# A change to a kernel

A Trainium2 kernel in raw Bass. Each change is traced through the code before it is run; then its result is given, and at the end why.

## The inputs

From the reference program:

~~~python
D_MODEL = 1024
BATCH = 1
SEQ = 2048
DEPTH = 1
D_MIX = D_MODEL
D_POOL = D_MIX // 2
POOL_WINDOWS = (2, 4, 8, 16)
N_POOL_GROUPS = len(POOL_WINDOWS)
POOL_GROUP = D_POOL // N_POOL_GROUPS
D_CONV = D_MIX - D_POOL
CONV_WIDTH = 3
D_PROJ = D_POOL + 3 * D_CONV
N_EXPERTS = 16
N_EXPERT_GROUPS = 4
EXPERTS_PER_GROUP = N_EXPERTS // N_EXPERT_GROUPS
TOP_K = 2
D_EXPERT = D_MODEL // 2
EXPERT_BLOCK = 128
ALPHA = float((2 * DEPTH) ** 0.25)
BETA = float((8 * DEPTH) ** -0.25)
LN_EPS = 1e-5
kernel_name = "hybrid_pool_conv_grouped_moe_deepnorm"
_drawn_inputs = setup_inputs
def setup_inputs(seed: int = 0) -> dict:
    key = jax.random.key(seed)
    ks = jax.random.split(key, 20)
    f32 = jnp.float32
    nrm = lambda k, shape: jax.random.normal(k, shape, f32)
    return {
        "x": nrm(ks[0], (BATCH, SEQ, D_MODEL)),
        "ln_in_g": 1.0 + 0.02 * nrm(ks[1], (D_MODEL,)),
        "ln_in_b": 0.02 * nrm(ks[2], (D_MODEL,)),
        "w_in": nrm(ks[3], (DEPTH, D_MODEL, D_PROJ)) * D_MODEL ** -0.5,
        "pool_w": nrm(ks[4], (DEPTH, N_POOL_GROUPS, POOL_GROUP, POOL_GROUP)) * POOL_GROUP ** -0.5,
        "pool_scale": 1.0 + 0.1 * nrm(ks[5], (DEPTH, D_POOL)),
        "conv_w": nrm(ks[6], (DEPTH, CONV_WIDTH, D_CONV)) * CONV_WIDTH ** -0.5,
        "conv_b": 0.02 * nrm(ks[7], (DEPTH, D_CONV)),
        "w_out": nrm(ks[8], (DEPTH, D_MIX, D_MODEL)) * (D_MIX ** -0.5 * BETA),
        "ln1_g": 1.0 + 0.02 * nrm(ks[9], (DEPTH, D_MODEL)),
        "ln1_b": 0.02 * nrm(ks[10], (DEPTH, D_MODEL)),
        "w_router": nrm(ks[11], (D_MODEL, N_EXPERTS)) * D_MODEL ** -0.5,
        "router_bias": 0.01 * nrm(ks[12], (N_EXPERTS,)),
        "exp_w1": nrm(ks[13], (DEPTH, N_EXPERTS, D_MODEL, D_EXPERT)) * D_MODEL ** -0.5,
        "exp_w3": nrm(ks[14], (DEPTH, N_EXPERTS, D_MODEL, D_EXPERT)) * D_MODEL ** -0.5,
        "exp_w2": nrm(ks[15], (DEPTH, N_EXPERTS, D_EXPERT, D_MODEL)) * (D_EXPERT ** -0.5 * BETA),
        "ln2_g": 1.0 + 0.02 * nrm(ks[16], (DEPTH, D_MODEL)),
        "ln2_b": 0.02 * nrm(ks[17], (DEPTH, D_MODEL)),
    }
def setup_inputs(seed=0):
    import zlib
    import numpy as np
    out = dict(_drawn_inputs(seed))
    spreads = {}
    factors = {}
    for name, (base, spread) in spreads.items():
        noise = np.random.default_rng([zlib.crc32(name.encode()), seed]).standard_normal(out[name].shape)
        drawn = base * np.exp(spread * noise) if base else spread * noise
        out[name] = __import__('jax').numpy.asarray(drawn.astype(out[name].dtype))
    for name, factor in factors.items():
        out[name] = (out[name] * factor).astype(out[name].dtype)
    return out
~~~

## The kernel

This version passes the check below. Parts that the changes do not touch are left out, as marked.

~~~python
from contextlib import ExitStack
import numpy as np
import concourse.bass as bass
import concourse.mybir as mybir
F32 = mybir.dt.float32
F32R = mybir.dt.float32r
F16 = mybir.dt.float16
I32 = mybir.dt.int32
U32 = mybir.dt.uint32
ACT = mybir.ActivationFunctionType
ALU = mybir.AluOpType
AX = mybir.AxisListType
P = 128
SEQ = 2048
D = 1024
KT = D // P
CHUNK = 512
NCH = SEQ // CHUNK
# ... lines 19 to 21 left out
NG = len(WINDOWS)
# ... lines 23 to 28 left out
FT = DE // P
ALPHA = float(2.0 ** 0.25)
EPS = 1e-5
UNIT = 2048
RING = 8
RING1 = 4
CU = 12
# ... lines 36 to 40 left out
COLS = NE * CAP
NONE = float(SEQ)
ROW = D + NE
# ... lines 44 to 47 left out
class Chain:
    def __init__(self, eng, sem):
        self.eng, self.sem, self.n = eng, sem, 0
    def mark(self, ins):
        ins.then_inc(self.sem, 1)
# ... lines 53 to 56 left out
    def link(self, ins):
        self.need(self.mark(ins))
def carry(eng, sem):
    eng.sem_inc(sem, 1)
def build(nc, x, ln_in_g, ln_in_b, w_in, pool_w, pool_scale, conv_w, conv_b, w_out, ln1_g, ln1_b,
          w_router, router_bias, exp_w1, exp_w3, exp_w2, ln2_g, ln2_b, out):
    h0_dram = nc.dram_tensor("h0_scratch", (SEQ, D), F32).ap()
    def h0_tile(tile):
        return h0_dram[tile * P:(tile + 1) * P, :]
    def h0_rows(tile):
# ... lines 67 to 72 stand in the diff
    w1_v = exp_w1[0].rearrange("(g i) (k p) f -> i g p k f", p=P, g=NEG)
    w3_v = exp_w3[0].rearrange("(g i) (k p) f -> i g p k f", p=P, g=NEG)
    w2_v = exp_w2[0].rearrange("(g i) (k p) n -> i g p k n", p=P, g=NEG)
    with ExitStack() as ctx:
        def sb(name, shape, dt=F32):
            return ctx.enter_context(nc.sbuf_tensor(name, shape, dt))
        def sem(name):
            return ctx.enter_context(nc.semaphore(name))
# ... lines 81 to 84 left out
        ring_hi = sb("ring_hi", [P, RING, UNIT], F32R)
        ring_hi_end = nc.sbuf_base
        ring_at = ring_hi_end - 4 * RING * UNIT
        ring_lo = sb("ring_lo", [P, RING, UNIT], F32R)
        ring_lo_end = nc.sbuf_base
        stage = sb("stage", [P, 2, UNIT])
        ident = sb("ident", [P, P])
# ... lines 92 to 113 left out
        LOW = ARENA - (EU - 2) * UNIT
# ... lines 115 to 132 left out
        assert m.at <= arena_at + 4 * (LOW + UNIT)
        g_in = m("g_in", [P, D])
# ... lines 135 to 142 stand in the diff
        sum_b = m("sum_b", [P, HIST + CHUNK])
        sum_b_at = m.at - 4 * (HIST + CHUNK)
# ... lines 145 to 151 left out
        ps = m("ps", [P, NG])
        pw_raw = h1t[:, 0:NG, :]
        class Routing:
            def __init__(self, c, work, keep, rows, cols):
# ... lines 156 to 248 left out
        e = Place(ring_hi_end - 4 * (RING - EU) * UNIT, ring_hi_end)
# ... lines 250 to 253 left out
        e = Place(ring_lo_end - 4 * (RING - EU) * UNIT, ring_lo_end)
        arow = e("arow", [P, D])
        orow = e("orow", [P, D])
        acc = [ctx.enter_context(nc.psum_tensor(f"acc{i}", [P, 512], F32)) for i in range(4)]
        aux = ctx.enter_context(nc.psum_tensor("aux", [P, 512], F32))
        tp = [ctx.enter_context(nc.psum_tensor(f"tp{i}", [P, 4, P], F32)) for i in range(2)]
        logits = ctx.enter_context(nc.psum_tensor("logits", [P, 512], F32))
        first_banks = [tp, [a[:].rearrange("p (q t) -> p q t", t=P) for a in acc[2:4]], tp,
                       [a[:].rearrange("p (q t) -> p q t", t=P) for a in (aux, logits)]]
        x0_banks = [aux[:].rearrange("p (q t) -> p q t", t=P), acc[2][:].rearrange("p (q t) -> p q t", t=P)]
# ... lines 264 to 266 left out
        mix_v = [a[:, RING1 + 2:RING, :].rearrange("p u (k t) -> p (u k) t", t=CHUNK) for a in (ring_hi, ring_lo)]
        s_gin = sem("ln_in_g_loaded")
# ... lines 269 to 275 stand in the diff
        s_lo0 = sem("first_unit_half_lo")
        s_lo = sem("unit_lo")
# ... lines 278 to 290 left out
        s_free = [sem(f"sec_{n}_free") for n in ("c", "u", "v")] + [s_cv]
        s_z = sem("z_ready")
# ... lines 293 to 301 stand in the diff
        s_res = sem("res_taken")
        s_hres = [sem(f"hres_in{t}") for t in range(TPC)]
# ... lines 304 to 327 left out
        s_taken = sem("lists_taken")
# ... lines 329 to 369 left out
        def bc(ap, n=P):
            return ap.rearrange("(a d) -> a d", a=1).to_broadcast([n, ap.shape[0]])
# ... lines 372 to 378 stand in the diff
                    for i in range(2):
                        sp.dma_start(dst[:, :, i], w_in_v[:, :, s0 + i, j // 2, :]).then_inc(s_stage[j % 2], 16)
# ... lines 381 to 388 stand in the diff
            x_first(1)
            sp.dma_start(g_in[:], bc(ln_in_g)).then_inc(s_gin, 16)
# ... lines 391 to 402 stand in the diff
                v = (w1_v, w3_v, w2_v)[j // 2]
                kts = v.shape[3] // 2
                src = v[ex // NEG, ex % NEG, :, (j % 2) * kts:(j % 2 + 1) * kts, :]
                dst = staged(j)[:, 0, :].rearrange("p (k c) -> p k c", k=kts)
                sp.dma_start(dst, src).then_inc(s_stage[j], 16)
            for j in (0, 1, 4, 2, 3, 5):
                if j < 2:
# ... lines 410 to 416 stand in the diff
                load_expert(0, j)
            for ex in range(1, NE):
                for j in range(EU):
                    if ex == 1 and j == 2:
                        sp.wait_ge(s_gat, 32)
                    sp.wait_ge(s_elo[j // 2], (ex - 1) * 2 + j % 2 + 1)
                    load_expert(ex, j)
        @block.tensor
        def _(pe):
            def three(dst, w_hi, w_lo, x_hi, x_lo, start, stop):
                nc.tensor.matmul(dst, w_hi, x_hi, start=start, stop=False)
                nc.tensor.matmul(dst, w_hi, x_lo, start=False, stop=False)
                return nc.tensor.matmul(dst, w_lo, x_hi, start=False, stop=stop)
            def unit_cols(slot, lo, n):
                return [a[:, slot, lo:lo + n] for a in (ring_hi, ring_lo)]
            def section(slot, which, bank, cols=slice(0, CHUNK), ks=range(KT)):
                for k in ks:
                    w = unit_cols(slot, (2 * k + which) * P, P)
                    mm = three(acc[bank][:, cols], *w, ht_v[0][:, k, cols], ht_v[1][:, k, cols], k == 0, k == KT - 1)
                return mm
            def first_units():
                for h in range(2):
                    pe.wait_ge(s_trlo, 4 * h + 4)
                    cols = slice(h * 2 * P, (h + 1) * 2 * P)
                    for j in range(2):
                        for which in range(2):
                            bank = 2 * j + which
# ... lines 444 to 451 left out
                            mm = section(j, which, bank, cols, range(KT // 2, KT))
                            if h == 1:
                                mm.then_inc(s_sec[bank], 1)
                            elif bank == 2:
                                tr_tile(2)
            def transpose_h(rows, banks):
                by_k = rows.rearrange("p (c k) -> p k c", k=KT)
                for b in range(2):
                    for q in range(4):
                        mm = nc.tensor.transpose(banks[b][:, q, :], by_k[:, 4 * b + q, :], ident[:])
                    mm.then_inc(s_tr, 1)
            def transpose_tile(rows, sem_out, banks=tp):
                for b in range(2):
                    for q in range(4):
                        k = 4 * b + q
                        mm = nc.tensor.transpose(banks[b][:, q, :], rows[:, k * P:(k + 1) * P], ident[:])
                    mm.then_inc(sem_out, 1)
            def tr_tile(t):
                pe.wait_ge(s_h, t + 1)
# ... lines 471 to 487 stand in the diff
                    pe.wait_ge(s_h1tc, (c * TPC + t) * 2)
                transpose_tile(hres[:, t, :], s_h1t)
            def route_tile(c, t):
                pe.wait_ge(s_h1tc, (c * TPC + t + 1) * 2)
                tile = (c * TPC + t)
                dst = logits[:, bass.ds(tile * NE, NE)]
                for k in range(KT):
                    mm = nc.tensor.matmul(dst, h1t[:, k, :], wr[:, k, :], start=(k == 0), stop=(k == KT - 1))
                mm.then_inc(s_log, 1)
            LAST = NCH - 1
            second = logits[:, NT * NE + (TPC + 1) * NE:NT * NE + (TPC + 1) * NE + 1]
            before = logits[:, NT * NE:NT * NE + TPC * NE]
            counts = logits[:, NT * NE + TPC * NE:NT * NE + (TPC + 1) * NE]
            def ranks(c, last=False):
# ... lines 502 to 512 left out
                mm = nc.tensor.matmul(before, upper[:], rm[:].rearrange("p t e -> p (t e)"), start=False, stop=True)
                if last:
                    nc.tensor.matmul(counts, ones[:], seen[:], start=True, stop=False)
                    for t in range(TPC):
                        mm = nc.tensor.matmul(counts, ones[:], rm[:, t, :], start=False, stop=t == TPC - 1)
                mm.then_inc(s_pre, 1)
# ... lines 519 to 524 left out
            def h1_last(t, k):
                mm = nc.tensor.transpose(last_banks[t % 2][k // 4][:, k % 4, :], hres[:, t, k * P:(k + 1) * P], ident[:])
                if k % 4 == 3:
                    mm.then_inc(s_h1t, 1)
            def route_last(t, k):
# ... lines 530 to 532 left out
                mm = nc.tensor.matmul(logits[:, tile * NE:(tile + 1) * NE], (h1t, h1t_b)[t % 2][:, k, :], wr[:, k, :],
                                      start=(k == 0), stop=(k == KT - 1))
                if k == KT - 1:
                    mm.then_inc(s_log, 1)
# ... lines 537 to 540 left out
            def second_column():
                pe.wait_ge(s_hot2, 1)
                for t in range(TPC):
                    mm = nc.tensor.matmul(second, rt[LAST].hot_r[:, 0, t, :], col_2[:, t:t + 1],
                                          start=t == 0, stop=t == TPC - 1)
                mm.then_inc(s_lst2, 1)
            def list_tiles(c):
                if c == LAST:
                    pe.wait_ge(s_xtlo, 2)
                for k in range(2):
                    pe.wait_ge(s_hot, 2 * c + k + 1)
                    for t in range(TPC):
                        mm = nc.tensor.matmul(aux[:, k * COLS:(k + 1) * COLS], rt[c].hot_r[:, k, t, :],
                                              rt[c].hot_c[:, k, t, :], start=t == 0, stop=t == TPC - 1)
                mm.then_inc(s_lst, 1)
            def chunk(c, first, last):
                if first:
                    first_units()
                for j in range(2 if first else 0, 8):
                    g = j // 2
                    pe.wait_ge(s_lo, c * CU + j + 1)
# ... lines 562 to 564 left out
                    for which in range(2):
                        sct = (j % 2) * 2 + which
                        if g == 0 and not first:
                            pe.wait_ge(s_res, c * 2 * TPC - TPC + sct + 1)
                        if g > 0:
                            pe.wait_ge(s_free[sct], c * NG + g)
# ... lines 571 to 578 stand in the diff
                        if 2 <= j < 6:
                            h1_tile(c - 1, j - 2)
                def half(j, t, n, b):
                    for a in range(2):
                        for q in range(2):
                            k = 4 * a + 2 * b + q
                            w = [mix_v[i][:, k, t * P:(t + 1) * P] for i in range(2)]
                            xs = unit_cols(j % RING1, (2 * a + q) * 512, 512)
                            mm = three(acc[t][:], *w, *xs, b == 0 and a == 0 and q == 0, b == 1 and a == 1 and q == 1)
                    if b == 1:
                        mm.then_inc(s_out, 1)
                    return mm
# ... lines 591 to 597 stand in the diff
                    for t in range(TPC):
                        if j == 8:
                            pe.wait_ge(s_free[t], (c + 1) * NG)
# ... lines 601 to 608 stand in the diff
                            ranks(c - 1)
                    if b == 0:
                        mm.then_inc(s_used, 1)
                    if last and j == 9:
                        list_tiles(c - 1)
                if last:
                    pe.wait_ge(s_lo, c * CU + CU)
                    for t in range(TPC):
# ... lines 617 to 620 left out
                        if t == TPC - 1:
                            pe.wait_ge(s_res, c * 2 * TPC + TPC + 3)
                            pe.wait_ge(s_taken, c)
# ... lines 624 to 651 left out
            def up(e_of, which, used):
                for h in range(2):
                    pe.wait_ge(s_elo[which], e_of * 2 + h + 1)
                    for q in range(4):
                        k = 4 * h + q
                        xs = unit_cols(2 * which + h, q * 512, 512)
                        mm = three(acc[which][:], xt_hi[:, k, :], xt_lo[:, k, :], *xs,
                                   k == 0, k == KT - 1)
                mm.then_inc(used, 1)
            def down_first(parts):
                for k, n in parts:
                    pe.wait_ge(s_elo[2], k // 2 + 1)
                    xs = unit_cols(4 + k // 2, k % 2 * 1024 + n * 512, 512)
                    mm = three(acc[2 + n][:], ht_hi[:, k, :], ht_lo[:, k, :], *xs, k == 0, k == FT - 1)
                return mm
            def down(e_of, between=None):
                for h in range(2):
# ... lines 669 to 671 left out
                    for q in range(2):
                        k = 2 * h + q
                        for n in range(2):
                            xs = unit_cols(4 + h, q * 1024 + n * 512, 512)
                            mm = three(acc[2 + n][:], ht_hi[:, k, :], ht_lo[:, k, :], *xs,
                                       k == 0, k == FT - 1)
                mm.then_inc(s_w2, 1)
            def down_last():
                for h in range(2):
                    pe.wait_ge(s_elo[2], (NE - 1) * 2 + h + 1)
                for n in range(2):
                    for k in range(FT):
                        xs = unit_cols(4 + k // 2, (k % 2) * 1024 + n * 512, 512)
                        mm = three(acc[n][:], xt_hi[:, k, :], xt_lo[:, k, :], *xs, k == 0, k == FT - 1)
                    mm.then_inc((s_y0, s_w2)[n], 1)
            def hid_tile(b, bank=aux[:].rearrange("p (q t) -> p q t", t=P)):
# ... lines 688 to 690 left out
                for q in range(FT):
                    mm = nc.tensor.transpose(bank[:, q, :], hid[:, q * P:(q + 1) * P], ident[:])
                mm.then_inc(s_htr, 1)
# ... lines 694 to 708 left out
            for k in range(TPC, KT):
                mm = up_first(k)
            mm.then_inc(s_w1, 1)
# ... lines 712 to 764 left out
        def _(act):
            def split_hi(slot_in, landed, slot):
                act.wait_ge(s_stage[slot_in], landed)
                nc.scalar.copy(ring_hi[:, slot:slot + 1, :], staged(slot_in)).then_inc(s_hi, 1)
# ... lines 769 to 780 stand in the diff
                    elif j < 9:
                        q = (j - 1) // 2
# ... lines 783 to 787 left out
                split_hi(slot_in, landed, ja % RING1)
            def tr_hi(c, t):
                for b in range(2):
# ... lines 791 to 799 stand in the diff
            def route_exp(c):
                act.wait_ge(s_ex, c + 1)
                nc.scalar.activation(rt[c].prob[:], rt[c].shift[:], ACT.Exp).then_inc(s_exd, 1)
            def h1t_copy(c, t):
                if c >= 1 and t == 0:
                    act.wait_ge(s_lst, c)
                for b in range(2):
                    act.wait_ge(s_h1t, (c * TPC + t) * 2 + b + 1)
                    nc.scalar.copy(h1t[:, 4 * b:4 * b + 4, :], tp[b][:]).then_inc(s_h1tc, 1)
# ... lines 809 to 819 left out
            def load_consts():
                with nc.allow_non_contiguous_dma(reason="small vectors by channel"):
                    act.dma_start(cw[:], conv_w[0].rearrange("w (g p) -> p w g", p=P)).then_inc(s_const, 16)
                    act.dma_start(cb[:], conv_b[0].rearrange("(g p) -> p g", p=P)).then_inc(s_const, 16)
                    act.dma_start(ps[:], pool_scale[0].rearrange("(g p) -> p g", p=P)).then_inc(s_const, 16)
                act.dma_start(pw_raw, pool_w[0].rearrange("g c d -> c g d")).then_inc(s_const, 16)
                act.dma_start(wr[:], w_router.rearrange("(k p) e -> p k e", p=P)).then_inc(s_const, 16)
                act.dma_start(g_1[:], bc(ln1_g[0])).then_inc(s_const, 16)
                act.dma_start(b_1[:], bc(ln1_b[0])).then_inc(s_const, 16)
# ... lines 829 to 841 stand in the diff
                        alpha_h1(c - 1, j - 4)
                    if not first and 5 <= j < 9:
                        res_load(c, j - 5)
                    if j < 8 and j % 2 == 0:
                        if g > 0:
                            conv_mix_hi(c, g - 1)
                        if not (first and g == 0):
                            act.wait_ge(s_cv, c * NG + g)
# ... lines 850 to 860 stand in the diff
                        if not (first and g == 0):
                            act.wait_ge(s_pool, c * NG + g)
                        nc.scalar.copy(vext[:, HIST:], acc[2][:]).then_inc(s_free[2], 1)
                        act.wait_ge(s_pool, c * NG + g + 1)
                        nc.scalar.copy(mix_v[0][:, g, :], sum_a[:, HIST:]).then_inc(s_pohi, 1)
# ... lines 866 to 873 left out
                    if j == 8:
# ... lines 875 to 877 left out
                        if not first:
# ... lines 879 to 882 left out
            act.wait_ge(s_stage[0], 32)
            nc.scalar.copy(ring_hi[:, 0, 0:UNIT // 2], stage[:, 0, 0:UNIT // 2]).then_inc(s_hi0, 1)
            tr_hi(0, 1)
            nc.scalar.copy(ring_hi[:, 0, UNIT // 2:], stage[:, 0, UNIT // 2:]).then_inc(s_hi, 1)
# ... lines 887 to 895 left out
            def x_hi_0():
                for h in range(2):
                    act.wait_ge(s_xt, h + 1)
                    nc.scalar.copy(xt0_hi[:, 4 * h:4 * h + 4, :], x0_banks[h]).then_inc(s_xthi, 1)
                nc.scalar.copy(gate_0, xg_0[:, D:D + 1]).then_inc(s_gcol, 1)
# ... lines 901 to 922 left out
            def x_hi(b):
                for h in range(2):
                    act.wait_ge(s_xt, b * 2 + h + 1)
                    nc.scalar.copy(xt_hi[:, 4 * h:4 * h + 4, :], tp[h][:]).then_inc(s_xthi, 1)
            def gate_col(b, e_of):
                act.wait_ge(s_gat, b * 16 + 16)
                nc.scalar.copy(gate[:, bass.ds(b, 1)], xg[:, bass.ds(e_of + D, 1)]).then_inc(s_gcol, 1)
            def hid_hi(b):
                act.wait_ge(s_htr, b + 1)
                bank = hid_0[:] if isinstance(b, int) and b == 0 else aux[:].rearrange("p (k t) -> p k t", t=P)
                nc.scalar.copy(ht_hi[:], bank).then_inc(s_hthi, 1)
            def silu(b):
# ... lines 935 to 937 left out
                bank = acc[3] if isinstance(b, int) and b == 0 else acc[0]
                nc.scalar.activation(act_a[:], bank[:], ACT.Silu).then_inc(s_silu, 1)
# ... lines 940 to 1003 left out
        def _(dve):
            ch = Chain(dve, s_dve)
            V = nc.vector
            def split_lo(slot_in, count, slot):
                dve.wait_ge(s_hi, count)
                hi, lo = (a[:, slot:slot + 1, :] for a in (ring_hi, ring_lo))
                V.tensor_tensor(lo, staged(slot_in), hi.bitcast(F32), ALU.subtract).then_inc(s_lo, 1)
            def unit_ahead(c, j, last):
                ja = j + RING1 - 1
# ... lines 1013 to 1021 left out
            def norm_rows(n, rows, g, b, done, mv=mv, rstd=rstd):
# ... lines 1023 to 1026 left out
                V.scalar_tensor_tensor(out=rows, in0=rows, scalar=rstd[:], in1=b, op0=ALU.mult, op1=ALU.add).then_inc(done, 1)
            def ln_h(c, t, n):
                if isinstance(c, int) and c == 0:
                    rows = hres[:, t, :]
                    dve.wait_ge(s_x0[t], 16)
                else:
                    rows = hrow[:, t % 2, :]
# ... lines 1034 to 1036 left out
            def ln_h1(c, t, n):
                rows = hres[:, t, :]
# ... lines 1039 to 1049 left out
            def tr_lo(c, t):
                for b in range(2):
                    dve.wait_ge(s_trhi, (c * TPC + t) * 2 + b + 1)
                    cols = (slice(None), slice(4 * b, 4 * b + 4), slice(t * P, (t + 1) * P))
                    bank = first_banks[t] if isinstance(c, int) and c == 0 else tp
                    V.tensor_tensor(ht_v[1][cols], bank[b][:], ht_v[0][cols].bitcast(F32), ALU.subtract)\
                        .then_inc(s_trlo, 1)
            def z_rows(c, g):
# ... lines 1058 to 1060 left out
                V.tensor_tensor(zext[:, 2:], zext[:, 2:], acc[0][:], ALU.mult).then_inc(s_z, 1)
                dve.wait_ge(s_z, c * NG + g + 1)
                V.tensor_copy(zhist[:, g, :], zext[:, CHUNK:]).then_inc(s_free[0], 1)
            def pool_rows(c, g):
# ... lines 1065 to 1077 left out
                for i in range(levels):
                    dst = bufs[i % 2]
                    lo = 2 * k - 1
                    ch.link(V.tensor_tensor(dst[:, lo:n], src[:, lo:n], src[:, lo - k:n - k], ALU.add))
                    src, k = dst, 2 * k
                ch.mark(V.scalar_tensor_tensor(out=sum_a[:, 2 * HIST:], in0=src[:, 2 * HIST:], scalar=1.0 / w,
                                               in1=vext[:, 2 * HIST:], op0=ALU.mult, op1=ALU.subtract))
                ch.link(V.tensor_tensor(sum_a[:, HIST:2 * HIST], src[:, HIST:2 * HIST], edge[:, g, :], ALU.mult))
                ch.link(V.tensor_tensor(sum_a[:, HIST:2 * HIST], sum_a[:, HIST:2 * HIST], vext[:, HIST:2 * HIST], ALU.subtract))
                V.tensor_copy(vhist[:, g, :], vext[:, CHUNK:]).then_inc(s_pool, 1)
            def conv_rows(c, g):
                dve.wait_ge(s_zt, c * NG + g + 1)
                ch.link(V.scalar_tensor_tensor(out=cacc[:], in0=zext[:, 1:1 + CHUNK], scalar=cw[:, 1, g:g + 1],
                                               in1=cacc[:], op0=ALU.mult, op1=ALU.add))
                ch.link(V.scalar_tensor_tensor(out=cacc[:], in0=zext[:, 0:CHUNK], scalar=cw[:, 0, g:g + 1],
                                               in1=cacc[:], op0=ALU.mult, op1=ALU.add))
# ... lines 1094 to 1100 stand in the diff
            def conv_lo(c, g):
# ... lines 1102 to 1112 stand in the diff
                        dve.wait_ge(s_h, t + 1)
                    else:
                        dve.wait_ge(s_hres[t], c * 16)
                dve.wait_ge(s_out, c * 2 * TPC + n * TPC + t + 1)
                cols = hres[:, t, n * 512:(n + 1) * 512]
                V.scalar_tensor_tensor(out=cols, in0=cols, scalar=ALPHA, in1=acc[t][:], op0=ALU.mult,
                                       op1=ALU.add).then_inc(s_res, 1)
            def first_expert_lo(j):
                dve.wait_ge(s_ehi[j // 2], j % 2 + 1)
                V.tensor_tensor(ring_lo[:, j:j + 1, :], staged(j), ring_hi[:, j:j + 1, :].bitcast(F32),
                                ALU.subtract).then_inc(s_elo[j // 2], 1)
# ... lines 1124 to 1127 left out
            def route_shift(c):
                r = rt[c]
                lg = logits[:, c * TPC * NE:(c + 1) * TPC * NE].rearrange("p (t e) -> p t e", e=NE)
# ... lines 1131 to 1134 left out
            def route_wins(c):
                r = rt[c]
                te = [P, TPC, NE]
                if c == 0:
                    dve.wait_ge(s_const, 16 * N_CONST)
# ... lines 1140 to 1154 left out
            def route_mask(c):
# ... lines 1156 to 1169 left out
                V.scalar_tensor_tensor(out=tgi(r.mask), in0=r.glost[:].unsqueeze(3).to_broadcast(G4), scalar=-1.0,
                                       in1=tgi(r.top), op0=ALU.is_lt, op1=ALU.mult).then_inc(s_mask, 1)
# ... lines 1172 to 1175 left out
                V.tensor_tensor(r.gates[:].rearrange("p t (i g) -> p t g i", g=NEG), tgi(r.prob),
                                r.gden[:].unsqueeze(2).unsqueeze(3).to_broadcast(G4), ALU.mult).then_inc(s_gates, 1)
            def route_hots(c, last=False):
# ... lines 1179 to 1190 left out
                if last:
                    V.scalar_tensor_tensor(out=col_2[:], in0=r.col[:, 0, :], scalar=1.0,
                                           in1=ids[:, c * TPC:(c + 1) * TPC], op0=ALU.is_equal, op1=ALU.mult)
                    for t in range(TPC):
                        ins = V.tensor_scalar(r.hot_r[:, 0, t, :], iota_c[:, 0:P], r.row[:, 0, t:t + 1], None, ALU.is_equal)
                    ins.then_inc(s_hot2, 1)
                for k in range(2):
# ... lines 1198 to 1202 left out
                    for t in range(TPC):
                        if not (last and k == 0):
                            V.tensor_scalar(r.hot_r[:, k, t, :], iota_c[:, 0:P], r.row[:, k, t:t + 1], None, ALU.is_equal)
                        ins = V.tensor_scalar(r.hot_c[:, k, t, :], iota_c[:], r.col[:, k, t:t + 1],
                                              ids[:, c * TPC + t:c * TPC + t + 1], ALU.is_equal, ALU.mult)
                    ins.then_inc(s_hot, 1)
# ... lines 1209 to 1212 left out
            def take_lists(c):
                dve.wait_ge(s_lst, c + 1)
                flat = lists[:].rearrange("p k c -> p (k c)")
                V.tensor_tensor(flat, flat, aux[:], ALU.add).then_inc(s_taken, 1)
            def first_index():
                dve.wait_ge(s_taken, NCH - 1)
# ... lines 1219 to 1225 left out
            def chunk(c, first, last):
                n = [TPC if first else (c - 1) * 8 + 2 * TPC]
# ... lines 1228 to 1230 left out
                for j in range(CU):
# ... lines 1232 to 1239 left out
                    if j == 8 and not first:
# ... lines 1241 to 1243 left out
                    if j == 0 and c >= 2:
                        route_hots(c - 2)
# ... lines 1246 to 1261 stand in the diff
                        if g == 3 and first:
                            for gg, w in enumerate(WINDOWS):
                                ins = V.memset(edge[:, gg, :], 1.0 / w)
                            ch.link(ins)
                    if not first and j < 4:
# ... lines 1267 to 1269 left out
                    if not last:
                        if j in (5, 6):
                            ln_h(c + 1, j - 5, nth())
                        if j == 7:
                            h_turn(c + 1, 0)
# ... lines 1275 to 1281 stand in the diff
                                route_wins(c - 1)
                        if j == 9:
# ... lines 1284 to 1287 left out
                        if j == 10:
# ... lines 1289 to 1291 left out
                            if not first:
# ... lines 1293 to 1300 left out
                            residual(c, 1, 3)
                            unit_ahead(c, j, last)
# ... lines 1303 to 1309 stand in the diff
                            first_expert_lo(0)
                        if j == 10:
# ... lines 1312 to 1321 left out
            def x_lo_0():
                for h in range(2):
                    dve.wait_ge(s_xthi, h + 1)
                    V.tensor_tensor(xt0_lo[:, 4 * h:4 * h + 4, :], x0_banks[h], xt0_hi[:, 4 * h:4 * h + 4, :].bitcast(F32),
                                    ALU.subtract).then_inc(s_xtlo, 1)
# ... lines 1327 to 1335 left out
            V.tensor_tensor(ring_lo[:, 0, 0:UNIT // 2], stage[:, 0, 0:UNIT // 2], ring_hi[:, 0, 0:UNIT // 2].bitcast(F32),
                            ALU.subtract).then_inc(s_lo0, 1)
            tr_lo(0, 1)
            dve.wait_ge(s_hi, 1)
            V.tensor_tensor(ring_lo[:, 0, UNIT // 2:], stage[:, 0, UNIT // 2:], ring_hi[:, 0, UNIT // 2:].bitcast(F32),
                            ALU.subtract).then_inc(s_lo, 1)
# ... lines 1342 to 1350 left out
            for g, w in enumerate(WINDOWS):
                ins = V.tensor_scalar(edge[:, g, :], edge[:, g, :], float(w), None, ALU.min)
# ... lines 1353 to 1358 left out
            def x_lo(b):
                for h in range(2):
                    dve.wait_ge(s_xthi, b * 2 + h + 1)
                    V.tensor_tensor(xt_lo[:, 4 * h:4 * h + 4, :], tp[h][:], xt_hi[:, 4 * h:4 * h + 4, :].bitcast(F32),
                                    ALU.subtract).then_inc(s_xtlo, 1)
            def hid_rows(b):
# ... lines 1365 to 1370 left out
                V.scalar_tensor_tensor(out=hid[:], in0=act_a[:], scalar=col, in1=acc[1][:], op0=ALU.mult,
                                       op1=ALU.mult).then_inc(s_hid, 1)
            def hid_lo(b):
                dve.wait_ge(s_hthi, b + 1)
                bank = hid_0[:] if isinstance(b, int) and b == 0 else aux[:].rearrange("p (k t) -> p k t", t=P)
                V.tensor_tensor(ht_lo[:], bank, ht_hi[:].bitcast(F32),
                                ALU.subtract).then_inc(s_htlo, 1)
# ... lines 1378 to 1432 left out
            def final_sums(b):
# ... lines 1434 to 1439 left out
                for n in range(2):
                    cols = slice(n * 512, (n + 1) * 512)
                    ins = V.tensor_tensor(rrow[:, cols], srow[:, cols], acc[2 + n][:], ALU.add)
# ... lines 1443 to 1462 left out
            def final_last(b):
                dve.wait_ge(s_sgat, b * 16 + 16)
                dve.wait_ge(s_fm, b)
                for n in range(2):
# ... lines 1467 to 1474 left out
                    ins = V.bn_stats(fstats[:, n, :], srow[:, cols])
# ... lines 1476 to 1512 left out
            def turn_last(b, prev):
# ... lines 1514 to 1517 left out
                V.tensor_tensor(xt_lo[:, 0:FT, :], aux[:].rearrange("p (k t) -> p k t", t=P),
                                xt_hi[:, 0:FT, :].bitcast(F32), ALU.subtract).then_inc(s_htlo, 1)
# ... lines 1520 to 1532 left out
        def _(pool):
# ... lines 1534 to 1561 left out
            def gates_out(c):
                pool.wait_ge(s_gates, c + 1)
                carry(pool, s_pool_past)
                rows = h1_dram[c * CHUNK:(c + 1) * CHUNK, D:ROW].rearrange("(t p) e -> p t e", p=P)
                pool.dma_start(rows, rt[c].gates[:]).then_inc(s_gout, 16)
# ... lines 1567 to 1581 left out
            def x_load(c, t):
# ... lines 1583 to 1585 left out
                elif not (isinstance(c, int) and c == 1):
# ... lines 1587 to 1595 left out
            def chunk(c, first, last):
                n = TPC if first else (c - 1) * 8 + 2 * TPC
                if not last:
# ... lines 1599 to 1605 stand in the diff
                        h1_norm(c - 1, t, n)
                        n = n + 1
                if not last:
# ... lines 1609 to 1618 left out
                    if not first:
# ... lines 1620 to 1796 left out
~~~

## The check

Each version is built for the chip and then run in the instruction-level simulator with its race detector on. The run must end, and the outputs must be finite and agree with the reference within bounds. A version can fail by a data race, a semaphore race, a deadlock, NaN or inf, wrong values, a read of memory that it has not written, or a refusal by the build. The simulator fills memory that was never written with NaN and refuses most reads of bytes that still belong to an earlier tile. The race detector takes semaphore waits and drains, with what follows from them, as order. Queue order serves between TensorE's matmuls and transposes, except in the row-tile case below; on another engine it does not order a compute instruction's write after an earlier compute instruction's read, whatever the distance. It also counts as data races, when nothing orders them, two engines on one PSUM bank and 32-partition quadrant, reads included; two matmuls from different row tiles of one tiling mode into one bank and quadrant; and two Pool instructions in which different Q7 cores both read or both write the same 16 partitions, the cores being counted from each operand's start partition. A wait on an engine's compute instruction covers its earlier compute instructions. Most reads of SBUF or PSUM bytes last written under another tensor's name are refused, padding included.

## Change 1, to the kernel above

~~~diff
--- before.py
+++ after.py
@@ -67,6 +67,7 @@
         return h0_tile(tile).rearrange("(a r) (b f) -> (r b) a f", r=SUB, b=QUARTERS)
     h1_dram = nc.dram_tensor("h1_scratch", (SEQ, ROW), F32).ap()
     sum_dram = nc.dram_tensor("sum_scratch", (SEQ, D), F32).ap()
+    mapped_dram = nc.dram_tensor("mapped_out_scratch", (CU - 8, P, UNIT // 2), F32).ap()
     x_rows, out_rows = x[0], out[0]
     w_in_v = w_in[0].rearrange("(p k) (s g c) -> p k s g c", p=P, s=4, g=NG)
     w_out_v = w_out[0].rearrange("(a b r p) (n c) -> p b n a r c", p=P, a=2, b=2, n=2)
@@ -135,8 +136,7 @@
         g_in_at = m.at - 4 * D
         b_in = m("b_in", [P, D])
         hrow = m("hrow", [P, 2, D])
-        pw_hi = m("pw_hi", [P, NG, P], F32R)
-        pw_lo = m("pw_lo", [P, NG, P], F32R)
+        pw_t = m("pw_t", [P, NG, P])
         vext = m("vext", [P, HIST + CHUNK])
         sum_a = m("sum_a", [P, HIST + CHUNK])
         sum_a_at = m.at - 4 * (HIST + CHUNK)
@@ -269,7 +269,11 @@
         s_bin = sem("ln_in_b_loaded")
         s_const = sem("const_loaded")
         s_cset = sem("const_set")
-        s_pw = sem("pool_w_split")
+        s_pwt = sem("pool_w_transposed")
+        s_pw = sem("pool_w_scaled")
+        s_wm = sem("out_rows_mapped")
+        s_wmc = sem("mapped_rows_copied")
+        s_wmst = sem("mapped_rows_stored")
         s_stage = [sem(f"stage{j}_in") for j in range(EU)]
         s_hi = sem("unit_hi")
         s_hi0 = sem("first_unit_half_hi")
@@ -293,9 +297,6 @@
         s_zt = sem("conv_last_tap")
         s_pool = sem("pooled")
         s_pohi = sem("pooled_hi_done")
-        s_polo = sem("pooled_lo_done")
-        s_pm = sem("pool_mapped")
-        s_pmhi = sem("pool_mix_hi")
         s_cvhi = sem("conv_mix_hi")
         s_mix = sem("mix_lo")
         s_out = sem("out_acc")
@@ -372,7 +373,10 @@
         N_CONST = 8
         @block.sync
         def _(sp):
-            def load_mixer(j):
+            def mapped_out(u):
+                sp.wait_ge(s_wmc, u + 1)
+                sp.dma_start(mapped_dram[u], stage[:, u % 2, 0:UNIT // 2]).then_inc(s_wmst, 16)
+            def load_mixer(j, first=False):
                 if j < 8:
                     s0 = 2 if j % 2 == 0 else 0
                     dst = stage[:, j % 2, :].rearrange("p (k s c) -> p k s c", k=KT, s=2)
@@ -381,8 +385,11 @@
                 else:
                     n, b = divmod(j - 8, 2)
                     dst = stage[:, j % 2, :].rearrange("p (a r c) -> p a r c", a=2, r=2)
-                    for i in range(2):
-                        sp.dma_start(dst[:, i], w_out_v[:, b, n, i]).then_inc(s_stage[j % 2], 16)
+                    if first:
+                        sp.dma_start(dst[:, 0], w_out_v[:, b, n, 0]).then_inc(s_stage[j % 2], 16)
+                    else:
+                        sp.dma_start(stage[:, j % 2, 0:UNIT // 2], mapped_dram[j - 8]).then_inc(s_stage[j % 2], 16)
+                    sp.dma_start(dst[:, 1], w_out_v[:, b, n, 1]).then_inc(s_stage[j % 2], 16)
             def x_first(t):
                 sp.dma_start(hres[:, t, :], x_rows[t * P:(t + 1) * P, :]).then_inc(s_x0[t], 16)
             x_first(0)
@@ -391,12 +398,18 @@
             sp.dma_start(b_in[:], bc(ln_in_b)).then_inc(s_bin, 16)
             for j in range(CU):
                 if j >= 2:
+                    if j >= 10:
+                        mapped_out(j - 10)
+                        sp.wait_ge(s_wmst, 16 * (j - 9))
                     sp.wait_ge(s_lo, j - 1)
-                load_mixer(j)
+                load_mixer(j, True)
                 if j < 2:
                     x_first(j + 2)
             for c in range(1, NCH):
                 for j in range(CU):
+                    if c == 1 and j < 2:
+                        mapped_out(2 + j)
+                        sp.wait_ge(s_wmst, 16 * (3 + j))
                     sp.wait_ge(s_lo, c * CU + j - 1)
                     load_mixer(j)
             def load_expert(ex, j):
@@ -410,7 +423,6 @@
                     sp.wait_ge(s_lo, MU - 1 + j)
                 elif j == 4:
                     sp.wait_ge(s_mix, 2 * NCH * NG)
-                    sp.wait_ge(s_pmhi, NCH * NG)
                 elif j == 5:
                     sp.wait_ge(s_taken, NCH - 1)
                     sp.wait_ge(s_gout, 16 * (NCH - 1))
@@ -471,17 +483,21 @@
                 if t >= 2:
                     pe.wait_ge(s_trlo, 4)
                 transpose_h(hres[:, t, :], first_banks[t])
-            def pool_map(c, g):
-                if isinstance(c, int) and c == 0 and g == 0:
-                    pe.wait_ge(s_pw, 2)
-                    pe.wait_ge(s_const, 16 * N_CONST)
-                pe.wait_ge(s_polo, c * NG + g + 1)
-                if not (isinstance(c, int) and c == 0 and g == 0):
-                    pe.wait_ge(s_mix, (c * NG + g) * 2)
-                if c >= 2 and g == 0:
-                    pe.wait_ge(s_taken, c - 1)
-                three(aux[:], pw_hi[:, g, :], pw_lo[:, g, :], mix_v[0][:, g, :], mix_v[1][:, g, :], True, True)\
-                    .then_inc(s_pm, 1)
+            def pool_turn():
+                pe.wait_ge(s_const, 16 * N_CONST)
+                for g in range(NG):
+                    mm = nc.tensor.transpose(aux[:, g * P:(g + 1) * P], pw_raw[:, g, :], ident[:])
+                mm.then_inc(s_pwt, 1)
+            def map_out(j):
+                u = j - 8
+                pe.wait_ge(s_pw, 1)
+                if u > 0:
+                    pe.wait_ge(s_wmc, u)
+                pe.wait_ge(s_stage[j % 2], (j // 2 + 1) * 32)
+                rows = stage[:, j % 2, :].rearrange("p (a r c) -> p a r c", a=2, r=2)
+                for q, bank in enumerate((aux, logits)):
+                    mm = nc.tensor.matmul(bank[:], pw_t[:, 2 * (u % 2) + q, :], rows[:, 0, q, :], start=True, stop=True)
+                mm.then_inc(s_wm, 1)
             def h1_tile(c, t):
                 pe.wait_ge(s_h1, c * TPC + t + 1)
                 if t >= 1:
@@ -571,8 +587,10 @@
                         section(slot, which, sct).then_inc(s_sec[sct], 1)
                     if j == 0 and c >= 2:
                         list_tiles(c - 2)
-                    if j % 2 == 0 and g > 0:
-                        pool_map(c, g - 1)
+                    if first and j == 3:
+                        pool_turn()
+                    if first and j >= 4:
+                        map_out(j + 4)
                     if not first:
                         if 3 <= j < 7:
                             route_tile(c - 1, j - 3)
@@ -591,7 +609,7 @@
                 for j in range(8, 10 if last else CU):
                     n, b = divmod(j - 8, 2)
                     if j == 8:
-                        pe.wait_ge(s_mix, (c * NG + 3) * 2)
+                        pe.wait_ge(s_mix, (c * NG + 2) * 2)
                     if j == 9:
                         pe.wait_ge(s_mix, (c * NG + 4) * 2)
                     pe.wait_ge(s_lo, c * CU + j + 1)
@@ -601,8 +619,6 @@
                         if j == 10:
                             pe.wait_ge(s_res, c * 2 * TPC + t + 1)
                         mm = half(j, t, n, b)
-                        if j == 8 and t == 1:
-                            pool_map(c, 3)
                         if last and j == 9 and t == 0:
                             ranks(c - 1)
                         if j == 11 and t == 1 and c >= 1:
@@ -769,12 +785,20 @@
             def split_hi_expert(ex, j):
                 act.wait_ge(s_stage[j], (ex + 1) * 16 + (MU // 2 * 32 if j < 2 else 0))
                 nc.scalar.copy(ring_hi[:, j:j + 1, :], staged(j)).then_inc(s_ehi[j // 2], 1)
+            def map_copy(u):
+                act.wait_ge(s_wm, u + 1)
+                for q, bank in enumerate((aux, logits)):
+                    ins = nc.scalar.copy(stage[:, u % 2, q * 512:(q + 1) * 512], bank[:])
+                ins.then_inc(s_wmc, 1)
+                act.wait_ge(s_wmc, u + 1)
             def unit_ahead(c, j, last):
                 ja = j + RING1 - 1
                 if ja >= CU and last:
                     return
                 slot_in = ja % 2
                 landed = (c * (CU // 2) + (ja // 2) + 1) * 32
+                if isinstance(c, int) and c == 0 and ja >= 8:
+                    map_copy(ja - 8)
                 if not (isinstance(c, int) and c == 0 and j == 0):
                     if j == 0:
                         act.wait_ge(s_out, c * 2 * TPC)
@@ -791,9 +815,6 @@
                     act.wait_ge(s_tr, (c * TPC + t) * 2 + b + 1)
                     bank = first_banks[t] if isinstance(c, int) and c == 0 else tp
                     nc.scalar.copy(ht_v[0][:, 4 * b:4 * b + 4, t * P:(t + 1) * P], bank[b][:]).then_inc(s_trhi, 1)
-            def pool_mix_hi(c, g):
-                act.wait_ge(s_pm, c * NG + g + 1)
-                nc.scalar.activation(mix_v[0][:, g, :], aux[:], ACT.Copy, scale=ps[:, g:g + 1]).then_inc(s_pmhi, 1)
             def conv_mix_hi(c, g):
                 act.wait_ge(s_cv, c * NG + g + 1)
                 nc.scalar.copy(mix_v[0][:, NG + g, :], cacc[:]).then_inc(s_cvhi, 1)
@@ -829,13 +850,14 @@
                 act.dma_start(bias_bc[:], bc(router_bias)).then_inc(s_const, 16)
             def chunk(c, first, last):
                 for j in range(CU):
-                    if j == 9:
-                        pool_mix_hi(c, 3)
                     unit_ahead(c, j, last)
                     g = j // 2
-                    if first and j == 1:
-                        act.wait_ge(s_const, 16 * N_CONST)
-                        nc.scalar.copy(pw_hi[:], pw_raw).then_inc(s_pw, 1)
+                    if first and j == 4:
+                        act.wait_ge(s_pwt, 1)
+                        for gg in range(NG):
+                            ins = nc.scalar.activation(pw_t[:, gg, :], aux[:, gg * P:(gg + 1) * P], ACT.Copy,
+                                                       scale=ps[:, gg:gg + 1])
+                        ins.then_inc(s_pw, 1)
                     if not first and 3 <= j < 7:
                         h1t_copy(c - 1, j - 3)
                     if not first and 4 <= j < 8:
@@ -850,11 +872,9 @@
                         act.wait_ge(s_sec[1], c * NG + g + 1)
                         nc.scalar.copy(zext[:, 2:], acc[1][:]).then_inc(s_free[1], 1)
                     if j < 8 and j % 2 == 1:
-                        if g > 0:
-                            pool_mix_hi(c, g - 1)
                         act.wait_ge(s_z, c * NG + g + 1)
                         if not (first and g == 0):
-                            act.wait_ge(s_mix, (c * NG + g) * 2 - 1)
+                            act.wait_ge(s_mix, (c * NG + g) * 2)
                         nc.scalar.activation(cacc[:], zext[:, 2:], ACT.Identity, scale=cw[:, 2, g:g + 1],
                                              bias=cb[:, g:g + 1]).then_inc(s_zt, 1)
                         act.wait_ge(s_sec[2], c * NG + g + 1)
@@ -1094,7 +1114,7 @@
             def pooled_split(c, g):
                 dve.wait_ge(s_pohi, c * NG + g + 1)
                 V.tensor_tensor(mix_v[1][:, g, :], sum_a[:, HIST:], mix_v[0][:, g, :].bitcast(F32),
-                                ALU.subtract).then_inc(s_polo, 1)
+                                ALU.subtract).then_inc(s_mix, 1)
             def gate_rows(c, g):
                 dve.wait_ge(s_sec[3], c * NG + g + 1)
                 V.tensor_tensor(cacc[:], cacc[:], acc[3][:], ALU.mult).then_inc(s_cv, 1)
@@ -1102,11 +1122,6 @@
                 dve.wait_ge(s_cvhi, c * NG + g + 1)
                 V.tensor_tensor(mix_v[1][:, NG + g, :], cacc[:], mix_v[0][:, NG + g, :].bitcast(F32),
                                 ALU.subtract).then_inc(s_mix, 1)
-            def pool_mix_lo(c, g):
-                dve.wait_ge(s_pmhi, c * NG + g + 1)
-                V.scalar_tensor_tensor(out=mix_v[1][:, g, :], in0=aux[:], scalar=ps[:, g:g + 1],
-                                       in1=mix_v[0][:, g, :].bitcast(F32), op0=ALU.mult,
-                                       op1=ALU.subtract).then_inc(s_mix, 1)
             def residual(c, n, t):
                 if n == 0:
                     if isinstance(c, int) and c == 0:
@@ -1246,16 +1261,11 @@
                     if j == 1 and c >= 2:
                         take_lists(c - 2)
                     g = j // 2
-                    if first and j == 1:
-                        dve.wait_ge(s_pw, 1)
-                        V.tensor_tensor(pw_lo[:], pw_raw, pw_hi[:].bitcast(F32), ALU.subtract).then_inc(s_pw, 1)
                     if j < 8 and j % 2 == 0:
                         z_rows(c, g)
                         if g > 0:
                             conv_lo(c, g - 1)
                     if j < 8 and j % 2 == 1:
-                        if g > 0:
-                            pool_mix_lo(c, g - 1)
                         pool_rows(c, g)
                         conv_rows(c, g)
                         pooled_split(c, g)
@@ -1275,7 +1285,6 @@
                         if j == 8:
                             conv_lo(c, 3)
                             tr_lo(c + 1, 0)
-                            pool_mix_lo(c, 3)
                             unit_ahead(c, j, last)
                             h_turn(c + 1, 1)
                             if not first:
@@ -1303,7 +1312,6 @@
                     else:
                         if j == 8:
                             conv_lo(c, 3)
-                            pool_mix_lo(c, 3)
                             route_wins(c - 1)
                             route_mask(c - 1)
                         if j == 9:
@@ -1599,7 +1607,7 @@
                     x_load(c + 1, 0)
                     x_load(c + 1, 1)
                 if first:
-                    pool.wait_ge(s_pw, 2)
+                    pool.wait_ge(s_pw, 1)
                     route_consts()
                 if not first:
                     for t in range(TPC):
~~~

### Trace

**1. The diff, hunk by hunk.**
- `mapped_dram`: new DRAM scratch (4, 128, 1024).
- `pw_hi`, `pw_lo` become one F32 tile `pw_t`; later arena tiles move down 2048 bytes.
- Semaphores: `s_pwt`, `s_wm`, `s_wmc`, `s_wmst` are new; `s_polo`, `s_pm`, `s_pmhi` go; `s_pw` now counts to 1.
- SP: `mapped_out`, and two forms of `load_mixer` for units 8 to 11. The `s_pmhi` wait goes.
- PE: `pool_map` goes, with waits on `s_pw`, `s_const`, `s_polo`, `s_mix`, `s_taken`. `pool_turn` and `map_out` use banks `aux` and `logits`. The j == 8 wait becomes `(c*NG+2)*2`.
- ACT: `map_copy` is added; `pool_mix_hi` goes. The j == 1 block with the `s_const` wait goes, and a j == 4 block scales `pw_t`. The `cacc` wait rises by one.
- DVE: `pooled_split` now increments `s_mix`; `pool_mix_lo` and the `pw_lo` block go.
- Pool: `s_pw` wait is 1.

**2. Algebra.** `transpose(aux[...], pw_raw[:, g, :])` puts d on partitions and c on columns. `scale=ps[:, gg:gg+1]` multiplies by scale[d]. `map_out(8)` has b=0 and uses groups 0, 1; `map_out(9)` has b=1 and uses 2, 3. `rows[:, 0, q, :]` is the a=0 half, rows 2b+q of `w_out`. The product is the pool weight folded into `w_out`, so the formula holds. Both matmul operands are F32 in SBUF, 512 columns fit one bank.

**3. Stage and DRAM round trip.** Could the copy clash with a load? Unit 8 lands in slot 0 when `s_stage[0]` reaches 5*32 = 160, which `map_out(8)` awaits. `map_copy(0)` waits `s_wm` >= 1, writes `stage[:, 0, 0:1024]`, then waits its own `s_wmc` before `split_hi`. SP stores after `s_wmc` >= 1 and waits `s_wmst` >= 16, then `s_lo` >= 9, before loading unit 10. Unit 11 waits 32. In chunk 1, j = 0 and 1 wait 48 and 64. The first read of `mapped_dram` is at chunk 1, j = 8, after 64. Every load still gives 32 increments.

**4. Is there a cycle?** PE at j = 4 needs `s_pw` (ACT j = 4, after `s_pwt` from PE j = 3) and load 8 (`s_lo` >= 7, unit 6 split at j = 3). ACT j = 5 needs `s_wm` 1. PE j = 5 needs `s_wmc` 1 and load 9 (`s_lo` 8, unit 7, j = 4). PE j = 7 needs `s_wmc` 3 (ACT j = 7) and load 11 (`s_lo` 10, unit 9, j = 6, plus `s_wmst` 32). ACT j = 8 needs `s_wm` 4. Each edge points back to an earlier trip.

**5. Banks `aux` and `logits`.** Tile 3 of chunk 0 used both through `first_banks`. `first_units` at h = 1 waited `s_trlo` >= 8, so the readers are finished before `pool_turn`. `map_out(8)` overwrites `aux` after `s_pw`, that is, after ACT's reads. Later ones wait `s_wmc`. `route_tile(0, 0)` writes `logits` after `s_h1tc`, an ACT increment after `map_copy(3)`. The lost `s_taken` wait: `take_lists` runs at DVE j == 1, and PE's later `s_mix` waits in that chunk cover it before the next `list_tiles`.

**6. `s_mix` order.** Per chunk: pooled 0, conv 0, pooled 1, conv 1, and so on to 8, all on DVE. At j = 8 the product reads k = 0, 1, 4, 5, which needs 4 increments; 8c+4 is awaited. At j = 9 it awaits 8c+8. ACT's `cacc` overwrite at group g waits 2(4c+g), which includes `conv_lo(g-1)`. These match.

**7. `sum_a` written again.** Formerly DVE's read in `pooled_split` was ordered through PE and ACT before the next `pool_rows`. Is it still? ACT waits `s_mix` at 2(4c+g), covering `pooled_split(g-1)`, before its `vext` copy, and that copy is what `pool_rows` consumes. The wait inside `pool_rows` is left out, but the copy increments only `s_free[2]`, so that is the route. `mix_v` reuse across chunks rests on ACT's `s_out` wait at j = 0.

**8. `pw_raw` and Pool.** `s_pw` >= 1 follows `s_pwt`, hence the transposes, so both uses of `pw_raw` are past. `ps` at j = 4 is safe: PE waited `s_const` 128 in `pool_turn`, and ACT waits `s_pwt`.

**9. The removed `s_const` wait.** The old ACT block at chunk 0, j == 1 was `act.wait_ge(s_const, 16 * N_CONST)` before the copy of `pw_raw`. What else stood behind it? In the same trip ACT runs `nc.scalar.activation(cacc[:], zext[:, 2:], ACT.Identity, scale=cw[:, 2, g:g + 1], bias=cb[:, g:g + 1])`. `cw` and `cb` are written by DMAs in `load_consts` that signal only `s_const`. Issuing them on ACT's own queue orders nothing: the Trainium skill's DMA page makes the completion semaphore the author's ordering.

Candidates for another route at j = 1, g = 0:
- `unit_ahead(0, 1)`: ja = 4, waits on `s_stage`; not constants.
- `s_z` >= 1: from DVE `z_rows(0, 0)`. DVE's old `s_pw` wait at j == 1 is gone as well, and its printed `s_const` wait is in `route_wins`, for chunk 0's routing, much later.
- the `s_mix` wait is skipped when first and g == 0.
- `s_sec`: PE's first printed `s_const` wait is now `pool_turn`, issued after j = 3's sections. PE signals the j = 0 and 1 sections in `first_units`, before it.

So no printed chain joins the loads of `cw`, `cb` to this read. DVE's `conv_rows(0, 0)` reads `cw` columns 1 and 0 after `s_zt`, which inherits the same gap. ACT's lines 887 to 895, before the chunk loop, are left out.

**10. How it would show.** The loads are issued near the start, and ACT j = 1 comes after the first units' matmuls, so the bytes have probably landed and the values would be right. The detector still sees a DMA write and an engine read unordered.

**11. Arena shift.** `pw_t` is 2048 bytes smaller than the pair, so space shrinks. The placement lines for the expert staging are left out; `ps` and `pw_t` have their last use in chunk 0, ordered to SP by `s_wmc`.

**12. Weighing.** Mapping, stage traffic, PSUM sharing and counts hold. The one fault found is the unguarded `cw`/`cb` read in chunk 0, j = 1, where the deleted block held the wait. It does not depend on timing for the detector. The forecast is a data race, with the left-out ACT lines the only doubt.

Verdict before the run: it fails with a data race (chance of passing: 13 in 100).

### Result

The version failed with a data race.

~~~text
RaceCondition: Single-core race (core 0)
READ(cb_70) without proper synchronization with prior op WRITE(cb_70) that updates const_loaded to 32, but this READ only waited on const_loaded >= 0. The prior op is SDMA packets on HWDGE queue of Activation (qActDynamicHW) engines 0,1,2,3,4,5,6,7,8,9,10,11,12,13,14,15 (#1 on engine 0).
Prior Instruction I-4124 : ACT DMACopy out=[dt.float32@cb_70_set:[[4, 128], [1, 4], [1, 1]]] in=[dt.float32@in_conv_b_set:[[1, 128], [128, 4], [1, 1]]] queue=qActDynamicHW mode=Copy oob_is_err=True cce_op=AluOpType.bypass single_packet=False ant_dge_precooked=True  update:S[const_loaded]+=16
Current Instruction I-4149 : ACT Activation wait:S[z_ready]>=1 out=[dt.float32@cacc_65_set:[[512, 128], [1, 512]]] in=[dt.float32@zext_64_set+2:[[514, 128], [1, 512]], dt.float32@cb_70_set:[[4, 128], [1, 1]], dt.float32@cw_69_set+8:[[12, 128], [1, 1]], 0] func=ActivationFunctionType.Identity  update:S[conv_last_tap]++1
~~~

## Trying a fix

Step 9 found this fault. The WRITE of `cb_70` brings `const_loaded` to 32, and the READ waited on it only for 0; its own wait is `z_ready` >= 1. The deleted wait for 16 * 8 = 128 must return on ACT at j == 1.

~~~diff
--- before.py
+++ after.py
@@ -853,4 +853,6 @@
                     unit_ahead(c, j, last)
                     g = j // 2
+                    if first and j == 1:
+                        act.wait_ge(s_const, 16 * N_CONST)
                     if first and j == 4:
                         act.wait_ge(s_pwt, 1)
~~~

All eight loads in `load_consts` signal `s_const`, so 128 covers `cw` and `cb` before the `cacc` activation; `conv_rows` inherits that order through `s_zt`. The wait stands where the kernel that passes had it, so a new deadlock is unlikely, and no count or space total moves. The remaining risk is a fault that this race hid, in the shifted arena, the stage round trip or the left-out lines. The printed orders for `aux`, `logits` and `s_mix` hold on recount. Chance of passing: 82 in 100.

The patched version deadlocked.

~~~text
DeadlockException: Deadlock detected!
simulate(): machine quiescent with 46 timeline(s) still parked — deadlock:
  core 0 I-1286: parked on DeviceAcquire { device: Engine { engine: PE, component: WAIT_STAGE }, role: OTHER, parts: DeviceParts { mask: 65535, mode: 0 } }
  core 0 I-1286: parked on SemWait { wait: SyncWait { sync_type: semaphore, id: 157, ant_name: Some("res_taken"), wait_mode: sem_ge_imm, wait_value: Some(2), wait_reg: None }, receive_overhead_ns: 29 }
  core 0 I-1287: parked on DeviceAcquire { device: Engine { engine: PE, component: WAIT_STAGE }, role: OTHER, parts: DeviceParts { mask: 65535, mode: 0 } }
  core 0 I-1288: parked on DeviceAcquire { device: Engine { engine: PE, component: WAIT_STAGE }, role: OTHER, parts: DeviceParts { mask: 65535, mode: 0 } }
[cut]
~~~

### A second try, on top of the first

The reported race is gone, and a deadlock that it hid now shows; the first patch stands. In the uncut part, PE waits for `res_taken` >= 2. With c = 0 and t = 1, `c * 2 * TPC + t + 1` at j == 10 is that 2, so DVE has not taken the residual of tile 1. ACT holds the chain: at j = 9, `ja = j + RING1 - 1` is 12, and `ja >= 8` still calls `map_copy(4)`. That waits for `s_wm` >= 5, while `map_out` runs only for j = 4 to 7 and gives 4. ACT never splits unit 12 or goes on from there, so DVE likely stops before that residual. Step 4 ended at ACT j = 8. The condition needs the upper bound `CU`, since units from 12 on belong to chunk 1 and map nothing.

~~~diff
--- before.py
+++ after.py
@@ -798,5 +798,5 @@
                 slot_in = ja % 2
                 landed = (c * (CU // 2) + (ja // 2) + 1) * 32
-                if isinstance(c, int) and c == 0 and ja >= 8:
+                if isinstance(c, int) and c == 0 and 8 <= ja < CU:
                     map_copy(ja - 8)
                 if not (isinstance(c, int) and c == 0 and j == 0):
~~~

With `ja` limited to 8 to 11, `map_copy` runs for u = 0 to 3, as often as `map_out`, `mapped_out` and the four slices of `mapped_dram`. Unit 12 then waits only for its slot and its load; SP reaches that load after `s_wmc` 3, `s_wmst` 48 and `s_lo` 11, all given without ACT's j = 9. No space total moves. Chunks 1 to 3 and the expert part may still hide a race, in the shifted arena or in waits that the removed pool steps carried. Chance of passing: 80 in 100.

The patched version passed the check.

The run confirms both edits together: the order of the constant loads and the end of the deadlock; the patched version was not run on a chip. It cures both faults. ACT waits for all eight loads where `cw` and `cb` would do, as before the change, and the `w_out` mapping is kept whole. Where DVE stopped rested on left-out lines, and the run does not show it.

## Why change 1 failed

The rule comes from the Trainium skill's DMA page: only the full completion semaphore tells that a DMA's data has landed; the shared issuing queue does not. Before the change, `act.wait_ge(s_const, 16 * N_CONST)` stood in the same trip, ahead of the `cacc` activation. It was deleted with the `pw_hi` copy beside it, although it also guarded `cw` and `cb`.

The second fault has its own rule: a wait for a count that no remaining instruction can supply never ends. A helper called with an index ahead of the loop needs both ends of its range tested.

A chip is exposed to the first fault too: late bytes would give stale constants. How often that would happen is not run.

The trace in hindsight. The forecast was right. Step 9 decided it, naming `cw`, `cb` and the deleted wait; the message confirms `cb`.

Step 4 is false: "Each edge points back to an earlier trip" breaks at j = 9, which it did not trace. The second run showed a deadlock, which the race had hidden. The printed part of its message names only PE's wait; the code and the patch that passed place the cause at ACT's j = 9. Three of its listed edges also stay within one trip (PE on ACT at j = 4, 5 and 7), though they close no cycle.

Step 12's "counts hold" falls with it, and the fault it found was not the only one. The patched version bounds `ja` with `8 <= ja < CU` and passed.

Step 9's doubt about ACT's left-out lines is settled by the message. Step 7 leaned on an unprinted wait in `pool_rows`.

To carry over. When a block is deleted, list every later access that its semaphore wait also covered, on that engine and on the engines that are ordered through it, DMA-loaded constants above all. When a helper is called with an index that runs ahead of the loop, run the last trips too and compare each wait with the semaphore's final count.
